# A change to a kernel

A Trainium2 kernel in Tile. Each change is traced through the code before it is run; then its result is given, and at the end why.

## The inputs

From the reference program:

~~~python
D_MODEL = 1024
BATCH = 1
SEQ = 256
DEPTH = 2
CHUNK = 64
N_A_LAYERS = DEPTH // 2
N_B_LAYERS = DEPTH - N_A_LAYERS
A_HEADS = 8
A_KEY_DIM = 128
A_VAL_DIM = D_MODEL // A_HEADS
A_FORGET_DIM = A_HEADS * A_KEY_DIM
A_IN_DIM = 2 * A_FORGET_DIM + 2 * D_MODEL
B_HEADS = 16
B_HEAD_DIM = D_MODEL // B_HEADS
B_DIM = B_HEADS * B_HEAD_DIM
B_PAST_CHUNKS = 8
B_BAND = (B_PAST_CHUNKS + 1) * CHUNK
REL_CLIP = 256
N_REL = REL_CLIP + CHUNK
FFN_DIM = -(-8 * D_MODEL // (3 * 256)) * 256
NORM_EPS = 1e-6
N_MOD = 6
MASK_VALUE = -1e30
MIN_FORGET = 1e-30
DEPTH_2 = 1
N_MIXERS = 4
N_HEADS = 16
GROUP_HEADS = N_HEADS // N_MIXERS
HEAD_DIM = D_MODEL // N_HEADS
GROUP_WIDTH = GROUP_HEADS * HEAD_DIM
MOBA_BLOCK = 256
MOBA_TOPK = 3
NSA_KV_HEADS = 1
NSA_CMP_LEN = 32
NSA_CMP_STRIDE = 16
NSA_CMP_HIDDEN = 2 * HEAD_DIM
NSA_SEL_BLOCK = 64
NSA_SEL_TOPN = 16
NSA_WINDOW = 512
DIFF_QK_DIM = HEAD_DIM // 2
SWA_KV_HEADS = 2
SWA_WINDOW = 128
D_FF = 4 * D_MODEL
CONV_WIDTH = 3
Q_BLOCK = 128
def setup_inputs(seed=0):
    out = dict(first_inputs(seed))
    for name, value in second_inputs(seed + 1).items():
        if name != "x":
            out[name + "_2"] = value
    return out
def setup_inputs(seed=0):
    import zlib
    import numpy as np
    out = dict(_drawn_inputs(seed))
    spreads = {}
    factors = {'norm_mix': 6.692,
     'norm_ffn': 4.598,
     'a_out_norm': 8.0,
     'kv_norm': 8.0,
     'kv_mod_b': 3.176,
     'attn_post_norm_2': 3.529,
     'ffn_pre_norm_2': 3.439,
     'ffn_post_norm_2': 52.672,
     'nsa_cmp_pos_k_2': 54.129,
     'nsa_cmp_b1_k_2': 200.0,
     'nsa_cmp_b1_v_2': 50.388,
     'diff_lambda_q1_2': 6.335,
     'diff_lambda_k1_2': 3.244,
     'diff_lambda_q2_2': 6.954,
     'diff_lambda_k2_2': 4.731,
     'diff_subln_2': 4.637,
     'swa_sinks_2': 117.296,
     'ffn_conv_b_2': 24.36,
     'nsa_cmp_w1_k_2': 3.253,
     'nsa_cmp_w2_k_2': 3.364,
     'nsa_cmp_pos_v_2': 6.331}
    for name, (base, spread) in spreads.items():
        noise = np.random.default_rng([zlib.crc32(name.encode()), seed]).standard_normal(out[name].shape)
        drawn = base * np.exp(spread * noise) if base else spread * noise
        out[name] = jnp.asarray(drawn.astype(out[name].dtype))
    for name, factor in factors.items():
        out[name] = (out[name] * factor).astype(out[name].dtype)
    return out
~~~

## The kernel

This version passes the check below. Parts that the changes do not touch are left out, as marked.

~~~python
import math
from contextlib import ExitStack
import numpy as np
import concourse.bass as bass
import concourse.tile as tile
from concourse import mybir
from concourse._compat import with_exitstack
F32 = mybir.dt.float32
F32R = mybir.dt.float32r
I32 = mybir.dt.int32
AF = mybir.ActivationFunctionType
OP = mybir.AluOpType
AX = mybir.AxisListType
P = 128
# ... lines 15 to 29 left out
def _tables():
# ... lines 31 to 47 left out
    for h in LEVELS[2:]:
        pair.append((si // (2 * h) == ti // (2 * h)) & (si % (2 * h) < h) & (ti % (2 * h) >= h))
    pair.append(si == ti)
# ... lines 51 to 80 left out
        self.fn, self.units, self.cost, self.before = fn, list(units), cost, None
def weave(main, side, start=0.0, end=1.0):
    if not side:
        return list(main)
    total = sum(s.cost for s in main)
    side_total = sum(s.cost for s in side)
    out, done, j, sdone = [], 0.0, 0, 0.0
    for m in main:
        while j < len(side) and done >= total * (start + (end - start) * sdone / side_total):
            out.append(side[j])
            sdone += side[j].cost
            j += 1
        out.append(m)
# ... lines 94 to 97 left out
def kernel_body(ctx: ExitStack, tc: tile.TileContext, x, c, mod_w, mod_b, norm_mix, norm_ffn,
                      ffn_w_in, ffn_w_out, a_w_in, a_w_out, a_lb, a_out_norm, kv_norm, kv_mod_w,
                      kv_mod_b, kv_w, b_w_q, b_w_o, b_rel_bias, final_norm, attn_pre_norm_2,
                      attn_post_norm_2, ffn_pre_norm_2, ffn_post_norm_2, w_in_2, w_out_2,
# ... lines 102 to 107 left out
    PE, DV, SC, GP, SY = nc.tensor, nc.vector, nc.scalar, nc.gpsimd, nc.sync
    PE, DV, SC, GP, SY = [DEV.wrap(e) if DEV else e for e in (PE, DV, SC, GP, SY)]
    cst = ctx.enter_context(tc.tile_pool(name="cst", bufs=1))
    big = ctx.enter_context(tc.tile_pool(name="big", bufs=1))
    wts = ctx.enter_context(tc.tile_pool(name="wts", bufs=1))
    wk = ctx.enter_context(tc.tile_pool(name="wk", bufs=2))
    phase = {}
    ps = ctx.enter_context(tc.tile_pool(name="ps", bufs=1, space=bass.MemoryType.PSUM))
    ctx.enter_context(tc.manual_schedule())
    def slot(i, dt=F32, w=2048):
        return big.tile([P, w], dt, name=f"s{i}", tag=f"s{i}", bufs=1)
    def bank(tag="b", bufs=3):
        return ps.tile([P, 512], F32, name="pb_" + tag, tag=tag, bufs=bufs)
# ... lines 121 to 127 left out
    def ph(w, name, bufs=2, dt=F32, tag=None):
        return phase["p"].tile([P, w], dt, name=name, tag=tag or name, bufs=bufs)
    def small(w, name, bufs=2, dt=F32):
        return wk.tile([P, w], dt, name=name, tag=name, bufs=bufs)
# ... lines 132 to 137 left out
        u.raw = wts.tile([P, UNIT], F32, name="w_raw", tag="w_raw", bufs=RAW_BUFS)[:, :u.k * u.w]
# ... lines 139 to 144 left out
        hi = wts.tile([P, UNIT], F32R, name="w_hi", tag="w_hi", bufs=WT_BUFS)[:, :n]
        lo = wts.tile([P, UNIT], F32R, name="w_lo", tag="w_lo", bufs=WT_BUFS)[:, :n]
# ... lines 147 to 149 left out
        u.hi = hi.rearrange("p (k w) -> p k w", k=u.k)
        u.lo = lo.rearrange("p (k w) -> p k w", k=u.k)
# ... lines 152 to 173 left out
    def run(steps):
# ... lines 175 to 178 left out
        for st in steps:
            pump()
            for u in st.units:
                assert units[pos] is u and state["conv"] > pos
# ... lines 183 to 239 left out
    def out_proj(w, ks, operand, evac, nlast=2):
        box = {}
        def first(i, u):
            if i == 0:
                box["a"] = [acc_bank() for _ in range(4)]
            hi, lo = operand(ks[i])
            acc_pairs(box["a"], u, hi, lo, range(4), i == 0, False)
        n0 = len(ks) - nlast
        def last(*us):
            for j in range(4):
                for i, u in enumerate(us, n0):
                    hi, lo = operand(ks[i])
                    acc_pairs(box["a"], u, hi, lo, [j], False, i == len(ks) - 1)
                evac(j, box["a"][j])
        st = [Step(lambda u, i=i: first(i, u), [unit_row(w, P * ks[i])], 2.6) for i in range(n0)]
        st.append(Step(last, [unit_row(w, P * k) for k in ks[n0:]], 2.6 * nlast))
        return st
# ... lines 257 to 278 left out
    sinks_b = cst.tile([P, 4], F32, name="sinks_b")
# ... lines 280 to 323 left out
    def load_vectors():
        for n, (o, r, ap) in VB.items():
# ... lines 326 to 335 left out
        GP.dma_start(sinks_b, bass.AP(tensor=swa_sinks_2.tensor, offset=swa_sinks_2.offset, ap=[[0, P], [1, 4]]))
    def c_prep():
# ... lines 338 to 341 left out
        DV.tensor_copy(crep, ca[:, :, None].to_broadcast([P, KT, 32]))
    def square(src, w=512):
        sq = small(512, "sq", 3)
        SC.activation(sq[:, :w], src, AF.Square)
        return sq
    def x_sum(b):
        sq = small(512, "sq", 3)
# ... lines 349 to 353 left out
        SC.activation(m, m, AF.Ln, bias=epsc, scale=1.0 / D)
        SC.activation(m, m, AF.Exp, scale=-0.5)
        st0["w", b] = small(256, "nt", 3)[:, 0:P]
        DV.tensor_copy(st0["w", b], m.to_broadcast([P, P]))
    def x_stat():
# ... lines 359 to 361 left out
        st0["r"] = small(512, "rstd", 2)[:, 0:S]
# ... lines 363 to 376 left out
    def rstd_of(st, w=256, name="rstd", bufs=2):
        r = small(512, name, bufs)[:, :w]
        SC.activation(r, st, AF.Ln, bias=epsc, scale=1.0)
        SC.activation(r, r, AF.Exp, scale=-0.5)
# ... lines 381 to 385 left out
    def vec_prep2():
# ... lines 387 to 400 left out
        DV.tensor_scalar(sinks_8, sinks_b, 8.0, None, op0=OP.mult)
# ... lines 402 to 408 left out
    def gemv(w, c0, dst, bias):
        box = {}
        def acc(k, u):
# ... lines 412 to 417 left out
            if k == KT - 1:
                box["s"] = small(256, "gsb", 2)
# ... lines 420 to 422 left out
    def gemv_v(w, c0, dst, bias):
        box = {}
        def acc(k, u):
            if k == 0:
                box["a"] = [ph(512, "lk", 2), ph(512, "lq", 2)]
# ... lines 428 to 432 left out
        def total():
# ... lines 434 to 437 left out
            box["s"] = small(256, "gsb", 2)
# ... lines 439 to 446 left out
        DV.scalar_tensor_tensor(dst, sc, 1.0, gain, op0=OP.add, op1=OP.mult)
# ... lines 448 to 451 left out
    def apply_parts(tag, slots, A, B, rstd, lag=0, k0=0, k1=KT):
        if k0 == 0:
            hi = slot(slots[0], F32R).rearrange("p (k t) -> p k t", k=KT)
            lo = slot(slots[1], F32R).rearrange("p (k t) -> p k t", k=KT)
            ubox[tag] = (hi, lo)
        hi, lo = ubox[tag]
        ts = {}
        for i in range(k0, k1 + 1 + lag):
            if i < k1:
                t = small(256, "nt", 3)
# ... lines 462 to 464 left out
            if k0 <= k < k1:
                if B is None:
                    SC.copy(hi[:, k], ts[k])
                else:
                    SC.activation(hi[:, k], ts[k], AF.Identity, bias=B[:, k:k + 1], scale=1.0)
            k = i - lag - 1
            if k >= k0:
                if B is None:
# ... lines 473 to 518 left out
    def gemv_half(i, h):
        c0 = 128 * (2 * h + 1 - i)
        def acc(n, u):
# ... lines 522 to 529 left out
            if n == 3:
                gbox[i] = small(256, "gsb", 2)[:, 0:P]
# ... lines 532 to 566 left out
    def start_u():
        load_vectors()
        open_phase("hg")
        tab["m"] = ph(12 * P, "mtab", 1, F32R)
        tab["p"] = ph(6 * 32, "pairm", 1, I32)
        SY.dma_start(tab["p"], t_pair)
        tab["raw"] = ph(4096, "x", 2)[:, 0:12 * P]
        SY.dma_start(tab["raw"], t_span)
        SY.dma_start(late, t_late)
    def start_w():
        vec_prep2()
        a = vcol("a_lb")
        z = small(KT, "lbz", 1)
        DV.tensor_sub(z, a, a)
        SC.activation(z, z, AF.Exp)
        r = small(KT, "lbr", 1)
# ... lines 583 to 596 left out
    steps.append(Step(start_hgrn))
    qg = []
    for j in range(4):
        def ev_q(p, j=j):
            SC.activation(T["q"][:, 2 * j:2 * j + 2].rearrange("p k t -> p (k t)"), p, AF.Silu)
        qg.append(lin_A(wa, 256 * j, act("u0"), ev_q, acc_bank))
    for j in range(4):
        def ev_g(p, j=j):
            SC.activation(T["sg"][:, 2 * j:2 * j + 2].rearrange("p k t -> p (k t)"), p, AF.Silu)
        qg.append(lin_A(wa, 3072 + 256 * j, act("u0"), ev_g))
# ... lines 607 to 613 left out
    for j in range(4):
        def ev_f(p, j=j):
            sg = small(512, "sig", 2)
# ... lines 617 to 634 left out
    def hg_lf(p):
        f = T["f"][:, 2 * p:2 * p + 2].rearrange("p k t -> p (k t)")
        l2 = small(512, "sig", 2)
        DV.tensor_scalar(l2, f, 1e-30, 2.0 ** -60, op0=OP.max, op1=OP.min)
        SC.activation(l2, l2, AF.Ln, scale=2.0 ** 60)
# ... lines 640 to 643 left out
    def hg_t(p):
# ... lines 645 to 649 left out
        hi = ph(512, "lfh", 2, F32R)
        lo = ph(512, "lfl", 2, F32R)
# ... lines 652 to 654 left out
    def hg_e(p, h, i):
        if h == 0 and i == 0:
            X[p] = ph(4096, "x", 2).rearrange("p (h l b t) -> p h l b t", h=2, l=8, b=2)
        hi, lo = LF[p]
# ... lines 659 to 679 left out
    def hg_s(p, ls):
        b = acc_bank() if p < 3 else bank()
        if ls == (0,):
            if p < 2:
                AB[p] = ph(512, f"ab{p}", 1)
# ... lines 685 to 687 left out
            A1[p] = ph(256, "a1", 2)
            CB[p] = ph(P, "cb", 2)
# ... lines 690 to 721 left out
        for i, l in enumerate(ls):
            m = tab["p"][:, 32 * (l - 3):32 * (l - 2)]
            DV.copy_predicated(CB[p].rearrange("p (a t) -> p a t", a=4), m[:, None, :].to_broadcast([P, 4, 32]),
# ... lines 725 to 740 left out
    def hg_n(p):
# ... lines 742 to 747 left out
        o = small(512, "sig", 2)
        DV.scalar_tensor_tensor(o, OP_[p], vcol("a_out_norm"), r, op0=OP.mult, op1=OP.mult)
        DV.tensor_mul(o, o, T["sg"][:, 2 * p:2 * p + 2].rearrange("p k t -> p (k t)"))
        hi = T["ohi"][:, 2 * p:2 * p + 2].rearrange("p k t -> p (k t)")
        lo = T["olo"][:, 2 * p:2 * p + 2].rearrange("p k t -> p (k t)")
        SC.copy(hi, o)
        DV.tensor_sub(lo, o, hi.bitcast(F32))
    def S_(f, *a, cost=1.0):
        return Step(lambda: f(*a), [], cost)
    hg = [S_(hg_load), S_(hg_lf, 0), v_steps[0], S_(hg_lf, 1), v_steps[1], S_(hg_t, 0), v_steps[2],
          v_steps[3]]
    es = [[S_(hg_e, p, h, i, cost=0.9) for h in range(2) for i in range(2)] for p in range(4)]
    hg += [es[0][0], es[0][1], v_steps[4], es[0][2], es[0][3], v_steps[5], S_(hg_t, 1)]
    hg += [S_(hg_g, 0, (0,), cost=0.1), S_(hg_g, 0, (1,), cost=0.1), v_steps[6], v_steps[7]]
    def hg_block(p):
        r = []
        for n, ls in enumerate(((0,), (1,), (2,), (3, 4), (5, 6), (7, 8))):
            for l in {0: (2,), 1: (3,), 2: (4, 5), 3: (6, 7)}.get(n, ()):
                r.append(S_(hg_g, p, (l,), cost=0.1))
            r.append(S_(hg_s, p, ls, cost=(0.4, 0.4, 0.4, 1.0, 1.0, 1.0)[n]))
            if p < 3 and n < 4:
                r.append(es[p + 1][n])
            if p < 2 and n == 1:
                r.append(S_(hg_lf, p + 2, cost=0.1))
            if p and n == 1:
                r.append(S_(hg_pv, p - 1, cost=1.9))
            if p and n == 3:
                r.append(S_(hg_n, p - 1, cost=0.9))
        if p < 3:
            r += [S_(hg_g, p + 1, (0,), cost=0.1), S_(hg_g, p + 1, (1,), cost=0.1)]
        if p < 2:
            r.append(S_(hg_t, p + 2, cost=0.5))
# ... lines 780 to 785 left out
    aproj = out_proj(a_w_out[0], list(range(KT)), lambda k: (T["ohi"][:, k], T["olo"][:, k]),
                     residual(lambda: mod(0, 2), stA))
    steps += weave(hg_block(3), aproj[:4]) + [S_(hg_pv, 3), aproj[4], S_(hg_n, 3), aproj[5]] + g05[:8 - NF] + aproj[6:]
    def apply_ffn(tag, slots, layer, stat, off_col):
        def f():
# ... lines 791 to 794 left out
            apply(tag, slots, A, mod(layer, 3), stat["r"])
        return f
    def ffn(w_gate, c_gate, w_up, c_up, w_out, rounds, u, gated, hidden, down, down_last, mid=None):
        HB = {}
        gu = []
        for r in range(rounds):
# ... lines 801 to 807 left out
            gu.append(gate + up)
# ... lines 809 to 817 left out
        for r in range(1, rounds):
            st += gu[r]
            for i in range(2):
                st.append(Step(lambda un, r=r, i=i: dn(r - 1, i, un), [unit_row(w_out, 256 * (r - 1) + P * i)], 2.6))
        st.append(Step(dn_last, [unit_row(w_out, 256 * (rounds - 1) + P * i) for i in range(2)], 5.2))
        return st
    def split_hidden(hid):
        hi = ph(512, "hhi", 2, F32R)
        lo = ph(512, "hlo", 2, F32R)
        SC.copy(hi, hid)
        DV.tensor_sub(lo, hid, hi.bitcast(F32))
        return (hi.rearrange("p (m t) -> p m t", m=2), lo.rearrange("p (m t) -> p m t", m=2))
    def swi_gate(r, g):
        sg = small(512, "sig", 2)
# ... lines 832 to 847 left out
    kv_gemv = [gemv_v(kv_mod_w, D * i, kvmodT[:, 8 * i:8 * i + 8], vcol("kv_mod_b")[:, 8 * i:8 * i + 8])
               for i in range(2)]
    steps += barrier(stA, apply_ffn("f0", (1, 2), 0, stA, 32), g05[8 - NF:8])
    def unit_bias(i):
        rb = b_rel_bias[0]
        n = P if i < 3 else 64
        src = bass.AP(tensor=rb.tensor, offset=rb.offset + (1 + 64 * i) * 16, ap=[[16, n], [D, 1], [1, D]])
        return Unit(1, D, [(0, D, src, 0, n)], raw=True)
    def bias_turn(i, u):
        if i == 0:
            A_["bias"] = ph(4096, "bias", 1).rearrange("p (h c) -> p h c", h=16)
            GP.memset(A_["bias"][0:64, :, 192:256], MASKED)
        n = P if i < 3 else 64
        for s in range(2):
            b = bank()
            PE.matmul(b[P - n:P], lhsT=flip[0:n, P - n:P], rhs=u.raw[0:n, 0, 512 * s:512 * s + 512], start=True,
                      stop=True)
            c0 = 64 * i + 32 * s
            SC.copy(A_["bias"][P - n:P, :, c0:c0 + 32], b[P - n:P].rearrange("p (c h) -> p h c", h=16))
    bias_steps = [Step(lambda u, i=i: bias_turn(i, u), [unit_bias(i)], 0.6) for i in range(4)]
    f0 = ffn(ffn_w_in[0], 0, ffn_w_in[0], FFN, ffn_w_out[0], 11, act("f0"), swi_gate, mul_hidden, down_T,
             down_T_last(residual(lambda: mod(0, 5), stB, True)))
    f0.insert(3, g05[8])
    steps += weave(f0, late_fin(kv_gemv + [gemv_mod(1, 0, gemv_v), gemv_mod(1, 1, gemv_v), bias_steps]), 0.04, 0.96)
    g12 = gemv_mod(1, 2)
    def kv_start():
        r = stB["r"]
        a_col(cols[:, 40:48], vcol("kv_norm"), kvmodT[:, 8:16])
        a_col(cols[:, 48:56], nmix[1], mod(1, 1))
        DV.tensor_mul(cols[:, 64:72], vcol("final_norm"), vcol("attn_pre"))
        apply("kv", (1, 2), cols[:, 40:48], kvmodT[:, 0:8], r)
        v = slot(6)
        A_["v"] = [v[:, 0:D], v[:, D:2 * D]]
    steps += barrier(stB, kv_start, g12[:NF])
    def u1_part(i):
        if i == 0:
            A_["u1"] = apply_parts("u1", (3, 4), cols[:, 48:56], mod(1, 0), stB["r"], 1)
        next(A_["u1"], None)
    u1 = [Step(lambda i=i: u1_part(i), [], 0.1) for i in range(10)]
    kv_v = []
    for j in range(2):
        def ev_v1(pp, j=j):
            for b in range(2):
                SC.copy(A_["v"][b][:, 512 * j:512 * j + 512], pp[b])
        kv_v += lin_B(kv_w, D + 512 * j, act("kv"), ev_v1)
    g14 = gemv_mod(1, 4)
    steps += kv_v[:2]
    qk_steps = []
    for j in range(4):
        def ev_k(p, j=j):
            A_["k", j] = ph(512, "lk", 2)
            SC.copy(A_["k", j], p)
        def ev_q1(p, j=j):
            A_["q", j] = ph(512, "lq", 2)
            SC.activation(A_["q", j], p, AF.Copy, scale=0.125)
        qk_steps.append(lin_A(kv_w, 256 * j, act("kv"), ev_k) + lin_A(b_w_q[0], 256 * j, act("u1"), ev_q1))
    def at_scores(qs, ks, alloc=acc_bank):
        bs = [alloc() for _ in qs]
        for i, (q_, k_) in enumerate(zip(qs, ks)):
            PE.matmul(bs[i][:, 0:P], lhsT=q_[:, 0:P], rhs=k_[:, 0:P], start=True, stop=True)
        for i, (q_, k_) in enumerate(zip(qs, ks)):
            PE.matmul(bs[i][:, P:384], lhsT=q_[:, P:S], rhs=k_, start=True, stop=True)
        return bs
    def add_max(t, mx, i, bs, b0, b1, init=-3e38):
        for blk, (cs, bias) in enumerate(((slice(0, P), b0), (slice(P, 384), b1))):
# ... lines 913 to 919 stand in the diff
                cs = slice(0, P) if b == 0 else slice(P, 384)
# ... lines 921 to 931 stand in the diff
    def scale_rows(t, r):
        for b in range(2):
            for i in range(2):
                cs = slice(0, P) if b == 0 else slice(P, 384)
                GP.tensor_scalar(t[:, i, cs], t[:, i, cs], r[:, 2 * b + i:2 * b + i + 1], 1.0, op0=OP.mult,
                                 op1=OP.mult)
    def transpose_p(t, i, eng=None):
        b = bank()
        for j in range(3):
            PE.transpose(b[:, P * j:P * j + P], t[:, i, P * j:P * j + P], ident)
        pt = ph(384, "pt", 4)
        (eng or SC.copy)(pt, b[:, 0:384])
        return pt
    def pv(o, pt, v0, v1, start, stop):
        PE.matmul(o, lhsT=v0, rhs=pt[:, 0:S], start=start, stop=False, skip_group_check=True)
        PE.matmul(o[:, P:S], lhsT=v1, rhs=pt[:, S:384], start=False, stop=stop, skip_group_check=True)
    def split_pair(o, hi, lo):
        SC.copy(hi, o)
        DV.tensor_sub(lo, o, hi.bitcast(F32))
    def l1_scores(p):
        cs = slice(256 * (p % 2), 256 * (p % 2) + 256)
        bs = at_scores([A_["q", p // 2][64 * e:64 * e + 64, cs] for e in range(2)],
                       [A_["k", p // 2][64 * e:64 * e + 64, cs] for e in range(2)])
        t = ph(768, "att", 4).rearrange("p (i c) -> p i c", i=2)
        mx = small(4, "mx", 3)
        for e in range(2):
            bi = A_["bias"][:, 2 * p + e]
            add_max(t, mx, e, bs, bi[:, P:S], bi)
        scale_rows(t, softmax2(t, mx, 1.0))
        A_["t", p] = t
    def l1_tr(p):
        A_["pt", p] = [transpose_p(A_["t", p], e, DV.tensor_copy if e else None) for e in range(2)]
    def l1_pv(p):
        if p == 0:
            A_["ohi"] = slot(5, F32R).rearrange("p (k t) -> p k t", k=KT)
            A_["olo"] = slot(7, F32R).rearrange("p (k t) -> p k t", k=KT)
        o = bank()
        for e in range(2):
            h = 2 * p + e
            pv(o[64 * e:64 * e + 64, 0:S], A_["pt", p][e], A_["v"][0][:, 64 * h:64 * h + 64],
               A_["v"][1][:, 64 * h:64 * h + 64], True, True)
        split_pair(o[:, 0:S], A_["ohi"][:, p], A_["olo"][:, p])
    def pipeline(items, stages, offsets):
        slots = []
        for i in range(len(items) + max(offsets)):
            sl = []
            for st_, off in reversed(list(zip(stages, offsets))):
                if 0 <= i - off < len(items):
                    sl.append(S_(st_, items[i - off], cost=0.8))
            slots.append(sl)
        return slots
    at = pipeline(list(range(8)), [l1_scores, l1_tr, l1_pv], [0, 2, 3])
    oproj = out_proj(b_w_o[0], list(range(KT)), lambda k: (A_["ohi"][:, k], A_["olo"][:, k]),
                     residual(lambda: mod(1, 2), stC))
    g13 = gemv_mod(1, 3)
    k0 = kv_v[2:4] + qk_steps[0][:2] + qk_steps[1][:2] + qk_steps[0][2:]
    g_side = late_fin([g12[NF:], g13, g14])
    steps += weave(k0, u1, 0.0, 0.6)
    for j in range(1, 4):
        side = g_side[NG * j - NG:NG * j]
        steps += weave(weave(qk_steps[j][2 if j == 1 else 0:], at[2 * j - 2] + at[2 * j - 1]), side)
    g_side = g_side[3 * NG:]
    steps += weave(at[6], kv_v[4:]) + weave(at[7] + at[8], g_side[:-1]) + oproj[:1] + g_side[-1:]
    steps += weave(at[9] + at[10], oproj[1:4]) + oproj[4:]
    g15 = gemv_mod(1, 5)
    steps += barrier(stC, apply_ffn("f1", (1, 2), 1, stC, 56), g15[:NF])
# ... lines 998 to 1000 left out
    B_ = {}
    DQ_SCALE = float(np.float32(32 ** -0.5))
    SL = [_slopes(i) for i in range(4)]
    stE, stF = {}, {}
    def final_residual(j, p):
# ... lines 1006 to 1011 left out
        hi, lo = ubox["b2"]
# ... lines 1013 to 1016 left out
        for k in ks:
            SC.activation(hi[:, k], hT()[:, k], AF.Identity, scale=cols[:, 64 + k:65 + k])
# ... lines 1019 to 1022 left out
        sf = ph(768, "att", 4)[:, 0:512]
        for k in ks:
            SC.activation(sf[:, 256 * (k % 2):256 * (k % 2) + 256], hT()[:, k], AF.Square,
                          scale=vcol("final_norm")[:, k:k + 1])
# ... lines 1027 to 1042 left out
    def b2_scale():
# ... lines 1044 to 1046 left out
        t = small(512, "sig", 2)[:, 0:256]
# ... lines 1048 to 1052 left out
    def b2_cols():
# ... lines 1054 to 1056 left out
        B_["r2c"] = ph(2, "r2c", 1)
# ... lines 1058 to 1063 left out
    def win_units(parts, kk=4):
        us = []
        for i in range(KT // kk):
            pcs, o = [], 0
            for c0, w in parts:
                ap = wi[P * kk * i:P * kk * (i + 1), c0:c0 + w]
                pcs.append((o, w, ap.rearrange("(k p) m -> p k m", p=P)))
                o += w
            us.append(Unit(kk, o, pcs))
# ... lines 1073 to 1104 left out
                        u.hi[:, k], u.lo[:, k], i == 0 and k == 0 and (b == 0 or w > 256), i == 1 and k == 3)
            if i == 1:
                evac(box["p"])
        return [Step(lambda u, i=i: half(i, u), [us[i]], 2.6) for i in range(2)]
    def scaled(dst, src):
        n = src.shape[-1] // S
        DV.tensor_mul(dst.rearrange("p (m t) -> p m t", m=n), src.rearrange("p (m t) -> p m t", m=n),
                      B_["r2"][:, None, :].to_broadcast([P, n, S]))
    def ev_pair(name):
        def f(p):
            scaled(B_[name].rearrange("p m t -> p (m t)"), p[0])
        return f
    def ev_v2(name):
        def f(p):
            for b in range(2):
                SC.activation(B_[name][:, b], p[b], AF.Identity, scale=B_["r2c"][:, b:b + 1])
        return f
    def ev_u5(p):
        scaled(B_["ncc"], p[0][:, 0:256])
        scaled(B_["nks"], p[0][:, 256:512])
        scaled(B_["nkw"], p[1][:, 0:256])
    def ev_sk(p):
        scaled(B_["sk0"], p[0][:, 0:256])
        scaled(B_["sk1"], p[0][:, 256:512])
    def ev_u6(p):
        ev_v2("v6")(p)
        g = ph(24, "gates", 1)
        B_["gates"] = g.rearrange("p (b h j) -> p b h j", b=2, h=4)
        gv = g.rearrange("p (b w) -> p b w", b=2)
        SC.activation(gv, B_["v6"][:, :, 128:140], AF.Exp, scale=-1.0)
        DV.tensor_scalar(g, g, 1.0, None, op0=OP.add)
        DV.reciprocal(g, g)
    p_mq = lin_At([(0, 256)], ev_pair("mq"))
    p_mk = lin_At([(256, 256)], ev_pair("mk"))
    p_mv = lin_Bt([(512, 256)], ev_v2("mv"))
    p_nq = lin_At([(768, 256)], ev_pair("nq"))
    p_u5 = lin_At([(1024, 128), (1152, 64), (1152, 64), (1280, 64), (1280, 64)], ev_u5, 2, acc_bank)
    p_u6 = lin_Bt([(1216, 64), (1344, 76), (2572, 128)], ev_u6)
    p_dq = lin_At([(1420, 256)], ev_pair("dq"))
    p_dk = lin_At([(1676, 256)], ev_pair("dk"))
    p_dv = lin_Bt([(1932, 256)], ev_v2("dv"))
    p_sq = lin_At([(2188, 256)], ev_pair("sq"))
    p_sk = lin_At([(2444, 64), (2444, 64), (2508, 64), (2508, 64)], ev_sk)
    def alibi(key, table, slopes, scale):
        B_["ab", key] = []
        for i in range(2):
            bt = ph(384, "alibi", 4)
            GP.tensor_scalar(bt, table, float(-slopes[i] / np.float32(scale)), 1.0, op0=OP.mult, op1=OP.mult)
            B_["ab", key].append(bt)
    def add_alibi(bs, key, sinks=None):
        t = ph(768, "att", 4).rearrange("p (i c) -> p i c", i=2)
        mx = small(4, "mx", 3)
        for i in range(2):
            bt = B_["ab", key][i]
            add_max(t, mx, i, bs, bt[:, 0:P], bt[:, P:384], -3e38 if sinks is None else sinks[:, i:i + 1])
        return t, mx
    def head_rows(q_, e, n=64):
        return q_[n * e:n * e + n]
    def tr2(key):
        B_["pt", key] = [transpose_p(B_["t", key], e, DV.tensor_copy if e else None) for e in range(2)]
    def finish_pair(o, k):
        split_pair(o, B_["hi"][:, k], B_["lo"][:, k])
    def m_sc(p):
        bs = at_scores([head_rows(B_["mq"][:, p], e) for e in range(2)],
                       [head_rows(B_["mk"][:, p], e) for e in range(2)], bank)
# ... lines 1170 to 1177 stand in the diff
            c0 = 64 * (2 * p + e)
            pv(o[64 * e:64 * e + 64, 0:S], B_["pt", ("m", p)][e], B_["mv"][:, 0, c0:c0 + 64],
               B_["mv"][:, 1, c0:c0 + 64], True, True)
        finish_pair(o[:, 0:S], p)
    def d_sc(p):
        bs = at_scores([head_rows(B_["dq"][:, p], i, 32) for i in range(4)],
                       [head_rows(B_["dk"][:, p], i, 32) for i in range(4)])
# ... lines 1185 to 1195 stand in the diff
            for i in range(2):
                cs = slice(0, P) if b == 0 else slice(P, 384)
                DV.scalar_tensor_tensor(ta[:, i, cs], tb[:, i, cs], rb[:, 2 * b + i:2 * b + i + 1], ta[:, i, cs],
                                        op0=OP.mult, op1=OP.add)
        B_["t", ("d", p)] = ta
    def d_pv(p):
        o = bank("gv", 1)
        for e in range(2):
            c0 = 64 * (2 * p + e)
            pv(o[64 * e:64 * e + 64, 0:S], B_["pt", ("d", p)][e], B_["dv"][:, 0, c0:c0 + 64],
               B_["dv"][:, 1, c0:c0 + 64], True, True)
        B_["do", p] = o
        B_["dsq", p] = square(o[:, 0:S], S)
    def d_norm(p):
        st = bank()
        PE.matmul(st[:, 0:S], lhsT=mean_64, rhs=B_["dsq", p][:, 0:S], start=True, stop=True)
        r = rstd_of(st[:, 0:S])
        t = small(512, "sig", 2)[:, 0:S]
        DV.scalar_tensor_tensor(t, B_["do", p][:, 0:S], cols[:, 72:73], r, op0=OP.mult, op1=OP.mult)
        finish_pair(t, 4 + p)
    def c_x():
        xp = ph(1024, "cx", 1)
        GP.memset(xp, 0.0)
        xp = xp.rearrange("p (l n) -> p l n", l=32)
        B_["xp"] = xp
        xv = B_["ncc"].rearrange("p (n l) -> p l n", l=16)
        for i in range(2):
            DV.tensor_add(xp[:, 16 * i:16 * i + 16, 0:15], xv[:, :, i:i + 15],
                          pos_t[:, 16 * i:16 * i + 16, None].to_broadcast([P, 16, 15]))
        B_["hid"] = [bank("gv", 1), acc_bank()]
    def c_hid(j, u):
        for l in range(8):
            g = l % 4
            for e in range(2):
                PE.matmul(B_["hid"][e][32 * g:32 * g + 32, 0:P], lhsT=B_["xp"][64 * e:64 * e + 64, 8 * j + l, :],
                          rhs=u.raw[64 * e:64 * e + 64, l, :], start=j == 0 and l < 4, stop=j == 3 and l >= 4,
                          tile_position=(64 * e, 32 * g), skip_group_check=True)
    def unit_w1(j):
        u = Unit(8, P, [], raw=True)
# ... lines 1235 to 1245 stand in the diff
        B_["hT"] = ph(32, "chid", 1).rearrange("p (e n) -> p e n", e=2)
        for e, n in enumerate(("b1_k", "b1_v")):
            SC.activation(B_["hT"][:, e, 0:15], B_["hsum"][:, 16 * e:16 * e + 15], AF.Gelu_apprx_tanh, bias=vcol(n))
        exp_tables()
    def c_kv():
        b = bank()
        PE.matmul(b[:, 0:15], lhsT=w2c[:, 0:128], rhs=B_["hT"][:, 0, 0:15], start=True, stop=True)
        PE.matmul(b[0:15, 64:128], lhsT=B_["hT"][:, 1, 0:15], rhs=w2c[:, 128:192], start=True, stop=True)
        B_["kc"] = ph(16, "kc", 1)
        B_["vc"] = ph(64, "vc", 1)
        DV.tensor_copy(B_["kc"][:, 0:15], b[:, 0:15])
        DV.tensor_copy(B_["vc"][0:15], b[0:15, 64:128])
    def c_sc():
        bs = [bank(), bank()]
        for p in range(2):
            for b in range(2):
                for e in range(2):
                    PE.matmul(bs[e][:, 30 * p + 15 * b:30 * p + 15 * b + 15],
                              lhsT=B_["nq"][64 * e:64 * e + 64, p, P * b:P * b + P],
                              rhs=B_["kc"][64 * e:64 * e + 64, 0:15], start=True, stop=True)
        s = ph(120, "csc", 1)
        for e in range(2):
            DV.scalar_tensor_tensor(s[:, 60 * e:60 * e + 60], bs[e][:, 0:60], 0.125, cmp_bias[:, 60 * e:60 * e + 60],
                                    op0=OP.mult, op1=OP.add)
        s8 = s.rearrange("p (g n) -> p g n", g=8)
        m8 = small(8, "m8", 1)
        r8 = small(8, "r8", 1)
        DV.tensor_reduce(m8, s8, axis=AX.X, op=OP.max)
        DV.tensor_sub(s8, s8, m8[:, :, None].to_broadcast([P, 8, 15]))
        SC.activation(s, s, AF.Exp)
        s4 = s.rearrange("p (g b n) -> p g b n", g=4, b=2)
        ok = cmp_ok.rearrange("p (b n) -> p b n", b=2)[:, None].to_broadcast([P, 4, 2, 15])
        DV.tensor_mul(s4, s4, ok)
        DV.tensor_reduce(r8, s8, axis=AX.X, op=OP.add)
        DV.tensor_scalar(r8, r8, 1e-30, None, op0=OP.max)
        DV.reciprocal(r8, r8)
        r4 = r8.rearrange("p (e q b) -> p e q b", e=2, q=2)
        for e in range(2):
            g = B_["gates"].rearrange("p b (q e) j -> p e q b j", e=2)[:, e, :, :, 0]
            DV.tensor_mul(r4[:, e], r4[:, e], g)
        DV.tensor_mul(s8, s8, r8[:, :, None].to_broadcast([P, 8, 15]))
        B_["cp"] = s8
    def c_tr():
        B_["cpt"] = ph(1024, "cpt", 1)
        for e in range(2):
            b = bank()
            for g in range(4):
                PE.transpose(b[0:15, P * g:P * g + P], B_["cp"][:, 4 * e + g, :], ident)
            SC.copy(B_["cpt"][0:15, 512 * e:512 * e + 512], b[0:15])
    def n_sc(it):
        p, j = it
        k_ = B_["nks" if j == 1 else "nkw"]
        bs = at_scores([head_rows(B_["nq"][:, p], e) for e in range(2)], [head_rows(k_, e) for e in range(2)])
        B_["t", ("n", it)] = add_alibi(bs, ("n", p))
# ... lines 1300 to 1306 stand in the diff
        B_["t", ("n", it)] = t
    def n_pv(it):
        p, j = it
        if j == 2:
            B_["no", p] = bank("gv", 1)
        o = B_["no", p]
        c0 = 0 if j == 1 else 64
        for e in range(2):
            pv(o[64 * e:64 * e + 64, 0:S], B_["pt", ("n", it)][e], B_["v6"][:, 0, c0:c0 + 64],
               B_["v6"][:, 1, c0:c0 + 64], j == 2, False)
    def n_end(p):
        o = B_["no", p]
        for e in range(2):
            PE.matmul(o[64 * e:64 * e + 64, 0:S], lhsT=B_["vc"][0:15, :],
                      rhs=B_["cpt"][0:15, 512 * e + 256 * p:512 * e + 256 * p + 256], start=False, stop=True,
                      skip_group_check=True)
        finish_pair(o[:, 0:S], 2 + p)
    def s_sc(p):
        k_ = B_["sk0" if p == 0 else "sk1"]
        bs = at_scores([head_rows(B_["sq"][:, p], e) for e in range(2)], [head_rows(k_, e) for e in range(2)])
# ... lines 1327 to 1334 stand in the diff
            c0 = 140 + 64 * p
            pv(o[64 * e:64 * e + 64, 0:S], B_["pt", ("s", p)][e], B_["v6"][:, 0, c0:c0 + 64],
               B_["v6"][:, 1, c0:c0 + 64], True, True)
        finish_pair(o[:, 0:S], 6 + p)
    def ab_step(it):
        kind, p = it
        if kind == "n":
            p, j = p
            if j == 1:
                return
        n = {"m": 0, "n": 1, "d": 2, "s": 3}[kind]
        alibi((kind, p), window if kind == "s" else causal, SL[n][2 * p:2 * p + 2],
              DQ_SCALE if kind == "d" else 0.125)
    def f2_evac(j, p):
        B_["y", j] = p
        sq = square(p)
        if j == 0:
# ... lines 1352 to 1358 stand in the diff
        st = bank()
        sq_prev = None
        for j in range(4):
            for m in range(2):
                k = 2 * j + m
                t = small(256, "nt", 3)
                DV.scalar_tensor_tensor(t, B_["y", j][:, 256 * m:256 * m + 256], vcol("attn_post")[:, k:k + 1], r,
                                        op0=OP.mult, op1=OP.mult)
                DV.tensor_add(hT()[:, k], hT()[:, k], t)
            sq = square(hT()[:, 2 * j:2 * j + 2].rearrange("p k t -> p (k t)"))
            stat_mm(st, sq, j)
        apply("f2", (1, 2), vcol("ffn_pre"), None, rstd_of(st[:, 0:256]))
    def conv_gate(r, g):
        z = small(512, "sig", 2)
        for m in range(2):
            f = 2 * r + m
            gm, zm = g[:, 256 * m:256 * m + 256], z[:, 256 * m:256 * m + 256]
            SC.activation(zm, gm, AF.Identity, bias=vcol("conv_b")[:, f:f + 1], scale=vc_t[:, 64 + f:65 + f])
            DV.scalar_tensor_tensor(zm[:, 1:256], gm[:, 0:255], vc_t[:, 32 + f:33 + f], zm[:, 1:256], op0=OP.mult,
                                    op1=OP.add)
            DV.scalar_tensor_tensor(zm[:, 2:256], gm[:, 0:254], vc_t[:, f:f + 1], zm[:, 2:256], op0=OP.mult,
                                    op1=OP.add)
        return z
    def conv_gelu(z):
        SC.activation(z, z, AF.Gelu_apprx_tanh)
    def down_B(acc, un, hi, lo, start, tbs=(0, 1), stop=False):
        for b in tbs:
            for i in range(2):
                mm3(acc[2 * b + i], hi[:, P * b:P * b + P], lo[:, P * b:P * b + P],
                    un.hi[:, 0, 512 * i:512 * i + 512], un.lo[:, 0, 512 * i:512 * i + 512], start, stop)
    def down_B_last(acc, us, h):
        exp_tables()
        for b in range(2):
            for f in range(2):
                down_B(acc, us[f], h[0][:, f], h[1][:, f], False, (b,), f == 1)
            ss = small(2, "ss", 2)
            for i in range(2):
                sq = small(512, "sq", 3)
                SC.activation(sq, acc[2 * b + i], AF.Square, accum_out=ss[:, i:i + 1])
            m = small(1, "ms", 2)
            DV.tensor_add(m, ss[:, 0:1], ss[:, 1:2])
            SC.activation(m, m, AF.Ln, bias=epsc, scale=1.0 / D)
            SC.activation(m, m, AF.Exp, scale=-0.5)
            for i in range(2):
                o = ph(512, "ot", 4)
                DV.scalar_tensor_tensor(o, acc[2 * b + i], m, B_["grow"][:, 512 * i:512 * i + 512], op0=OP.mult,
                                        op1=OP.mult)
                DV.tensor_add(o, o, B_["xtok"][b][:, 512 * i:512 * i + 512])
                SY.dma_start(out[0, P * b:P * b + P, 512 * i:512 * i + 512], o)
    def x_tok_step(b, j):
        if j == 0:
            B_.setdefault("xtok", []).append(slot(3 + b)[:, 0:D])
        p = bank("gv", 1)
        for i in range(4):
            PE.transpose(p[:, P * i:P * i + P], hT()[:, 4 * j + i, P * b:P * b + P], ident)
        SC.copy(B_["xtok"][b][:, 512 * j:512 * j + 512], p)
    def grow_load():
# ... lines 1416 to 1448 stand in the diff
    res = [S_(b2_res, j) for j in range(4)]
    for i, (m, sl) in enumerate(zip(main, slots)):
        steps += [m] + sl + (res[i - 14:i - 13] if 14 <= i < 18 else [])
    steps += proj[7:]
    steps.append(Step(f2_start))
    f2 = ffn(ffn_w_gate_2[0], 0, ffn_w_up_2[0], 0, ffn_w_down_2[0], 16, act("f2"), conv_gate, mul_hidden, down_B, down_B_last, conv_gelu)
    steps += weave(f2, [S_(grow_load)] + [S_(x_tok_step, b, j) for b in range(2) for j in range(2)], 0.1, 0.7)
    load_early()
    run(steps)
    phase["cm"].__exit__(None, None, None)
_INS = ["x", "c", "mod_w", "mod_b", "norm_mix", "norm_ffn", "ffn_w_in", "ffn_w_out", "a_w_in", "a_w_out",
        "a_lb", "a_out_norm", "kv_norm", "kv_mod_w", "kv_mod_b", "kv_w", "b_w_q", "b_w_o", "b_rel_bias",
        "final_norm", "attn_pre_norm_2", "attn_post_norm_2", "ffn_pre_norm_2", "ffn_post_norm_2", "w_in_2",
        "w_out_2", "nsa_cmp_pos_k_2", "nsa_cmp_w1_k_2", "nsa_cmp_b1_k_2", "nsa_cmp_w2_k_2",
        "nsa_cmp_pos_v_2", "nsa_cmp_w1_v_2", "nsa_cmp_b1_v_2", "nsa_cmp_w2_v_2", "diff_lambda_q1_2",
        "diff_lambda_k1_2", "diff_lambda_q2_2", "diff_lambda_k2_2", "diff_subln_2", "swa_sinks_2",
        "ffn_w_gate_2", "ffn_w_up_2", "ffn_conv_w_2", "ffn_conv_b_2", "ffn_w_down_2"]
def kernel(**inputs):
    import concourse.bacc as _bacc
    from concourse.bass_utils import run_bass_kernel_spmd
    nc = _bacc.Bacc("TRN2", target_bir_lowering=False, num_devices=1)
    arrays, aps = {}, []
    host = [(n, np.ascontiguousarray(inputs[n])) for n in _INS]
    host += list(zip(("t_early", "t_span", "t_pair", "t_late"), _tables()))
    for n, a in host:
        name = f"in_{n}_dram"
        arrays[name] = np.ascontiguousarray(a)
        aps.append(nc.dram_tensor(name, a.shape, mybir.dt.from_np(a.dtype), kind="ExternalInput").ap())
    out = nc.dram_tensor("out_0_dram", (1, S, D), F32, kind="ExternalOutput").ap()
    with tile.TileContext(nc) as tc:
        kernel_body(tc, *aps, out)
    r = run_bass_kernel_spmd(nc, [arrays], core_ids=[0])
    return r.results[0]["out_0_dram"]
~~~

## The check

Each version is built for the chip and then run in the instruction-level simulator with its race detector on. The run must end, and the outputs must be finite and agree with the reference within bounds. A version can fail by a data race, a semaphore race, a deadlock, NaN or inf, wrong values, a read of memory that it has not written, or a refusal by the build. The simulator fills memory that was never written with NaN and refuses most reads of bytes that still belong to an earlier tile. Tile gives a tile its slot at its first write; tiles of one tag take their slots in the order in which the code first writes them, while other ready work may be reordered; a deadlock over slots is found when the kernel is built.

## Change 1, to the kernel above

~~~diff
--- before.py
+++ after.py
@@ -913,7 +913,9 @@
             DV.tensor_tensor_reduce(t[:, i, cs], bs[i][:, cs], bias, op0=OP.add, op1=OP.max, scale=1.0, scalar=init,
                                     accum_out=mx[:, 2 * blk + i:2 * blk + i + 1])
     def softmax2(t, mx, scale, sinks=None):
-        sm = small(4, "sm", 3)
+        return softmax_inv(softmax_exp(t, mx, scale, sinks))
+    def softmax_exp(t, mx, scale, sinks=None):
+        sm = small(4, "sm", 4)
         DV.tensor_scalar(mx, mx, -scale, None, op0=OP.mult)
         for b in range(2):
             for i in range(2):
@@ -921,11 +923,16 @@
                 cc = 2 * b + i
                 SC.activation(t[:, i, cs], t[:, i, cs], AF.Exp, bias=mx[:, cc:cc + 1], scale=scale,
                               accum_out=sm[:, cc:cc + 1])
+        se = None
         if sinks is not None:
             se = small(4, "se", 2)
-            DV.tensor_add(se.rearrange("p (b i) -> p b i", b=2), mx.rearrange("p (b i) -> p b i", b=2),
-                          sinks[:, None, :].to_broadcast([P, 2, 2]))
+            for b in range(2):
+                DV.tensor_add(se[:, 2 * b:2 * b + 2], mx[:, 2 * b:2 * b + 2], sinks)
             SC.activation(se, se, AF.Exp)
+        return sm, se
+    def softmax_inv(s):
+        sm, se = s
+        if se is not None:
             DV.tensor_add(sm, sm, se)
         DV.reciprocal(sm, sm)
         return sm
@@ -1170,8 +1177,11 @@
         B_["t", ("m", p)] = add_alibi(bs, ("m", p))
     def m_ex(p):
         t, mx = B_["t", ("m", p)]
-        scale_rows(t, softmax2(t, mx, 0.125))
-        B_["t", ("m", p)] = t
+        B_["t", ("m", p)] = t, softmax_exp(t, mx, 0.125)
+    def ms_fin(kind, p):
+        t, s = B_["t", (kind, p)]
+        scale_rows(t, softmax_inv(s))
+        B_["t", (kind, p)] = t
     def m_pv(p):
         o = bank()
         for e in range(2):
@@ -1185,11 +1195,13 @@
         B_["t", ("d", p)] = add_alibi([bs[0], bs[2]], ("d", p)) + add_alibi([bs[1], bs[3]], ("d", p))
     def d_ex(p):
         ta, ma, tb, mb = B_["t", ("d", p)]
-        ra = softmax2(ta, ma, DQ_SCALE)
-        rb = softmax2(tb, mb, DQ_SCALE)
+        B_["t", ("d", p)] = ta, tb, softmax_exp(ta, ma, DQ_SCALE), softmax_exp(tb, mb, DQ_SCALE)
+    def d_fin(p):
+        ta, tb, sa, sb = B_["t", ("d", p)]
+        scale_rows(ta, softmax_inv(sa))
+        rb = softmax_inv(sb)
         DV.tensor_scalar(rb, rb, neg_lam, None, op0=OP.mult)
-        scale_rows(ta, ra)
-        B_["t", ("d", p)] = (ta, tb, rb)
+        B_["t", ("d", p)] = ta, tb, rb
     def d_mix(p):
         ta, tb, rb = B_["t", ("d", p)]
         for b in range(2):
@@ -1235,11 +1247,15 @@
         for e, w in ((0, nsa_cmp_w1_k_2), (1, nsa_cmp_w1_v_2)):
             u.pieces.append((0, P, w[0, 8 * j:8 * j + 8].rearrange("l d f -> d l f"), 64 * e, 64 * e + 64))
         return u
+    def c_copy():
+        for e in range(2):
+            g = ph(P, "cg", 2)
+            DV.tensor_copy(g, B_["hid"][e][:, 0:P])
+            B_["hid"][e] = g
     def c_sum():
         b = bank()
         for e in range(2):
-            g = ph(P, "cg", 2)
-            DV.tensor_copy(g, B_["hid"][e][:, 0:P])
+            g = B_["hid"][e]
             PE.matmul(b[:, 16 * e:16 * e + 15], lhsT=g, rhs=pick15, start=True, stop=True)
         B_["hsum"] = b
     def c_act():
@@ -1300,7 +1316,11 @@
     def n_ex(it):
         p, j = it
         t, mx = B_["t", ("n", it)]
-        r = softmax2(t, mx, 0.125)
+        B_["t", ("n", it)] = t, softmax_exp(t, mx, 0.125)
+    def n_fin(it):
+        p, j = it
+        t, s = B_["t", ("n", it)]
+        r = softmax_inv(s)
         r2 = r.rearrange("p (b i) -> p b i", b=2)
         DV.tensor_mul(r2, r2, B_["gates"][:, :, 2 * p:2 * p + 2, j])
         scale_rows(t, r)
@@ -1327,8 +1347,7 @@
         B_["t", ("s", p)] = add_alibi(bs, ("s", p), sinks_8[:, 2 * p:2 * p + 2])
     def s_ex(p):
         t, mx = B_["t", ("s", p)]
-        scale_rows(t, softmax2(t, mx, 0.125, sinks_b[:, 2 * p:2 * p + 2]))
-        B_["t", ("s", p)] = t
+        B_["t", ("s", p)] = t, softmax_exp(t, mx, 0.125, sinks_b[:, 2 * p:2 * p + 2])
     def s_pv(p):
         o = bank("gv", 1)
         for e in range(2):
@@ -1352,7 +1371,7 @@
             stF["p"] = bank()
         stF[j] = sq
         stat_lag(j, [stF])
-    proj = out_proj(w_out_2[0], [2, 3, 6, 7, 4, 0, 5, 1], lambda k: (B_["hi"][:, k], B_["lo"][:, k]), f2_evac, 1)
+    proj = out_proj(w_out_2[0], [2, 3, 4, 5, 6, 7, 0, 1], lambda k: (B_["hi"][:, k], B_["lo"][:, k]), f2_evac, 1)
     def f2_start():
         stat_lag(4, [stF])
         r = rstd_of(stF["p"][:, 0:256])
@@ -1416,33 +1435,36 @@
         B_["grow"] = ph(D, "grow", 1)
         GP.dma_start(B_["grow"], bass.AP(tensor=ffn_post_norm_2.tensor, offset=ffn_post_norm_2.offset,
                                          ap=[[0, P], [1, D]]))
-    items = [("n", (0, 2)), ("n", (0, 1)), ("n", (1, 2)), ("n", (1, 1)), ("s", 0), ("s", 1), ("d", 0), ("d", 1),
+    items = [("n", (0, 2)), ("n", (0, 1)), ("n", (1, 2)), ("n", (1, 1)), ("d", 0), ("d", 1), ("s", 0), ("s", 1),
              ("m", 0), ("m", 1)]
     f_sc = {"m": m_sc, "d": d_sc, "n": n_sc, "s": s_sc}
     f_ex = {"m": m_ex, "d": d_ex, "n": n_ex, "s": s_ex}
+    f_fin = {"m": lambda p: ms_fin("m", p), "d": d_fin, "n": n_fin, "s": lambda p: ms_fin("s", p)}
     f_pv = {"m": m_pv, "d": d_pv, "n": n_pv, "s": s_pv}
-    main = p_sq + p_sk + p_dq + p_dk + p_dv + p_mq + p_mk + p_mv + proj[:7]
+    main = p_dq + p_dk + p_dv + p_sq + p_sk + p_mq + p_mk + p_mv + proj[:7]
     slots = [[] for _ in range(len(main))]
     for i, it in enumerate(items):
         kind, p = it
         if kind == "n" and p[1] == 2:
             slots[2 * i + 4].append(S_(f_pv[kind], p))
             slots[2 * i + 6].append(S_(f_pv[kind], (p[0], 1)))
-            slots[2 * i + 8].append(S_(n_end, p[0]))
+            slots[2 * i + 7].append(S_(n_end, p[0]))
         elif kind != "n":
-            slots[min(2 * i + 4, 21)].append(S_(f_pv[kind], p))
+            slots[2 * i + 4 + (kind in "ds")].append(S_(f_pv[kind], p))
         if kind == "d":
-            slots[2 * i + 2].append(S_(d_mix, p))
-            slots[2 * i + 6].append(S_(d_norm, p))
-        slots[2 * i + 3 if i < 9 else 20].append(S_(tr2, it))
+            slots[2 * i + 3].append(S_(d_mix, p))
+            slots[2 * i + 7].append(S_(d_norm, p))
+        slots[2 * i + 3 + (kind == "d")].append(S_(tr2, it))
         slots[2 * i].append(S_(f_sc[kind], p))
         if i < 9:
             slots[2 * i].append(S_(ab_step, items[i + 1]))
         slots[2 * i + 1].append(S_(f_ex[kind], p))
+        slots[2 * i + 2].insert(0, S_(f_fin[kind], p))
     hid = [Step(lambda u, j=j: c_hid(j, u), [unit_w1(j)], 0.6) for j in range(4)]
     slots[0].insert(0, hid[3])
-    for i, f in ((1, c_sum), (2, c_act), (3, c_kv), (5, c_sc), (7, c_tr)):
-        slots[i].append(S_(f))
+    slots[0].insert(1, S_(c_copy))
+    for i, f in ((1, c_sum), (2, c_act), (3, c_kv), (5, c_sc), (6, c_tr)):
+        slots[i].insert(0, S_(f))
     steps += [Step(b2_start)] + p_u5[:1] + [Step(b2_scale)] + p_u5[1:2] + [Step(b2_cols)] + p_u5[2:]
     steps += p_nq[:1] + [S_(c_x), S_(ab_step, items[0])] + p_nq[1:] + hid[:1] + p_u6[:1] + hid[1:2] + p_u6[1:]
     steps += hid[2:3]
~~~

### Trace

1. Hunks, in order.
 - `softmax2` becomes `softmax_exp` plus `softmax_inv`. Tag `sm` goes from 3 to 4 buffers, and the `se` add becomes two [P, 2] adds.
 - `m_ex`, `s_ex`, `n_ex` and `d_ex` stop after the exponentials. `ms_fin`, `n_fin` and `d_fin` do the rest.
 - `c_copy` takes the two `cg` copies out of `c_sum`.
 - `proj` uses k order [2, 3, 4, 5, 6, 7, 0, 1].
 - `items` puts d before s, and `main` starts with dq, dk, dv, then sq, sk.
 - The slot numbers of pv, n_end, mix, norm, tr2 and c_tr move. `fin` is inserted at the front of slot 2i+2.

2. Does every slot index exist? `main` has eight projections of two steps each, plus `proj[:7]`, giving 23 slots, 0 to 22. The last item, m1 (i=9), has sc 18, ex 19, fin 20, tr2 21 and pv 22. Index 22 is the last legal one. Among the other large indices are norm of d1 at 10+7=17, pv of s1 at 14+5=19 and pv of m0 at 16+4=20. All exist.

3. The slot lists, built by hand in insertion order:
 - 0: hid3, c_copy, sc n02. 1: c_sum, ex n02. 2: c_act, fin n02, sc n01, ab n1.
 - 3: c_kv, tr n02, ex n01. 4: fin n01, pv n02, sc n12. 5: c_sc, tr n01, ex n12.
 - 6: c_tr, fin n12, pv n01, sc n11, ab d0. 7: n_end0, tr n12, ex n11.
 - 8: fin n11, pv n12, sc d0, ab d1. 9: tr n11, ex d0.
 - 10: fin d0, pv n11, sc d1, ab s0. 11: n_end1, mix d0, ex d1.
 - 12: fin d1, tr d0, sc s0, ab s1. 13: pv d0, mix d1, ex s0.
 - 14: fin s0, tr d1, sc s1, ab m0. 15: norm d0, pv d1, tr s0, ex s1.
 - 16: fin s1, sc m0, ab m1. 17: norm d1, pv s0, tr s1, ex m0.
 - 18: fin m0, sc m1. 19: pv s1, tr m0, ex m1. 20: fin m1, pv m0. 21: tr m1. 22: pv m1.
 For every item the order is sc, ex, fin, (mix), tr2, pv, so the tuple under `B_["t", ...]` has the form that each unpacking expects: two entries for n, m and s, four for `d_fin`, three for `d_mix`, and a plain tile for `tr2`.

4. Are the projections written before use? Step i of `main` precedes slot i. dq and dk end at main 3 and sc d0 is in slot 8. dv ends at 5 and pv d0 is in 13. sq and sk end at 9 and sc s0 is in 12. mq and mk end at 13 and sc m0 is in 16. mv ends at 15 and pv m0 is in 20. All hold.

5. Does `proj` read finished heads? main 16 reads k=2 (slot 7), 17 reads 3 (slot 11), 18 reads 4 (norm d0, 15), 19 reads 5 (norm d1, 17), 20 reads 6 (pv s0, 17), 21 reads 7 (pv s1, 19), 22 reads 0 (pv m0, 20), and `proj[7:]` reads 1 after slot 22. The tight pair is k=0: slot 20 precedes main 22. `unit_row(w, P * ks[i])` follows the same list, so weights and operands match.

6. Tag `gv` has one bank. Its tenants are hid[0] until c_copy (slot 0), n02 from 4 to n_end0 in 7, n12 from 8 to n_end1 in 11, d0 from 13 to norm in 15, d1 from 15 to norm in 17, then s0 in 17 and s1 in 19. In slot 15 norm d0 stands before pv d1, because i=4 appends before i=5; in slot 17 norm d1 stands before pv s0. No circular wait.

7. Accumulator banks: does d_sc, which takes four, meet a holder? hid[1] is released in slot 0 by c_copy, before sc n02. s1 is the last `acc_bank` user, in slot 14, and `add_max` reads it there; `out_proj` takes its four at main 16. The default allocator of `lin_At` is left out, but formerly d_sc in slots 12 and 14 also stood between two halves of a 256-wide projection, so slots 8 and 10 ask for the same number.

8. Tag `b`, three banks. hsum lives from slot 1 to c_act in slot 2, with at most one projection bank beside it. c_sc takes two in slot 5, after main 5 evacuated dv. c_tr in slot 6 takes one at a time beside sq's bank. m_sc takes two in slots 16 and 18, with no projection open. Within three.

9. Tag `att`, four buffers, in first-write order n02, n01, n12, n11, d0a, d0b, d1a, d1b, s0, s1, m0, m1. In slot 8 d0a and d0b replace n02 and n01, transposed in 3 and 5. In slot 10 d1a and d1b replace n12 (tr 7) and n11 (tr 9). In slot 12 s0 replaces d0b, last read by mix in 11; d0a's last reader is tr d0 in 12. Does sc s0 come first? No: i=4 appends tr2 before i=6 appends sc. s1 replaces d0a, last read by tr d0 in 12. m0 and m1 replace d1b (mix 13) and d1a (tr 14). Closed.

10. Small tags. `sm`: d0 takes two in 9, and rb is last read by mix d0 in 11, which precedes ex d1; d1's pair is done by mix in 13, before ex s0. At most two are live in four. `mx`: at most two of three, since the last reads are in ex. `se`: written in 13 and 15, read in 14 and 16. `pt`: s0's pair from 15 to 17 is consumed before tr s1 in the same slot, so at most two are live. `alibi`: n1's pair is last read by sc n11, before ab d0 in slot 6; d0's pair is read in 8, before ab s0 in 10.

11. `dsq` in tag `sq` (three buffers) now lives from 13 to 15 and from 15 to 17, with res steps between. `b2_res` is left out; formerly the d pv-to-norm spans of two slots also enclosed res steps 16 and 17, so the count between does not grow.

12. Values. `se[:, 2b:2b+2]` = mx + sinks with mx at index 2b+i equals the old broadcast form, and the operands are plain SBUF [P, 2] fp32 on VectorE. mx is already scaled by -scale there. `d_fin` negates rb by `neg_lam` before mix. `n_fin` multiplies by gates, written by `ev_u6` before `main`. The in-place GpSimd scaling ends before VectorE's mix or the PE transposes through Tile's tracked accesses. `c_copy` reads the hid banks after hid3, whose j=3 sets stop, and both `cg` buffers stay until c_sum.

13. c_tr writes `cpt` in slot 6 and n_end0 reads it in slot 7; `vc` is written in slot 3. Space grows by one [P, 4] buffer. The allocation of the `B_` projection tiles is left out: dq, dk and dv are now written at main 1, 3 and 5, and whether they share a tag with something live then cannot be seen.

14. No fault shows. The riskiest new access is the reuse of the d0 pair's `att` buffers by s0 in slot 12 and s1 in slot 14, closed by mix d0 in 11 and by `slots[2 * i + 3 + (kind == "d")].append(S_(tr2, it))`, which puts tr d0 in 12. The remaining doubt is the unseen tile placement. The forecast is a pass.

Verdict before the run: it passes the check (chance of passing: 88 in 100).

### Result

The version passed the check.

## Why change 1 passed

A near version deadlocked:

~~~text
DeadlockException: Deadlock detected!
Tile pb_gv_10217 (needed by I-10218, InstMatmult from kernel.py::946) is waiting for a slot of tag 'gv' of pool 'ps' (bufs=1); all of that tag's slots are held by pb_gv_10147.
Tile w_raw_10270 (needed by I-10271, InstDMACopy from kernel.py::142) is waiting for a slot of tag 'w_raw' (without tag= or offset=, a tile's tag is its name) of pool 'wts' (bufs=7); all of that tag's slots are held by w_raw_10021, w_raw_10074, w_raw_10136, w_raw_10215, w_raw_9837, w_raw_9904, w_raw_9958.
If the tiles on a line above must be live at the same time, raise bufs= for their tag or give some of them another tag.
  line 1478, in kernel: with tile.TileContext(nc) as tc:
~~~

From that version to this one (the hunks that bear on the fault; 9 others are left out):

~~~diff
--- before.py
+++ after.py
@@ -1431,7 +1451,7 @@
             slots[2 * i + 7].append(S_(n_end, p[0]))
         elif kind != "n":
-            slots[2 * i + 4 + (kind == "d")].append(S_(f_pv[kind], p))
+            slots[2 * i + 4 + (kind in "ds")].append(S_(f_pv[kind], p))
         if kind == "d":
-            slots[2 * i + 2].append(S_(d_mix, p))
+            slots[2 * i + 3].append(S_(d_mix, p))
             slots[2 * i + 7].append(S_(d_norm, p))
         slots[2 * i + 3 + (kind == "d")].append(S_(tr2, it))
~~~

The easiest break is the single bank of tag `gv`. `d_pv(1)` takes it in slot 2*5+5 = 15, and `d_norm(1)` reads it last in slot 2*5+7 = 17. `s_pv(0)` also needs that bank. Here `slots[2 * i + 4 + (kind in "ds")]` puts it in 2*6+5 = 17. The i=5 pass has already appended `d_norm`, so the norm's read precedes the new tile's first matmul. `s_pv(1)` lands in 19, after `finish_pair` of s0.

The near version added the extra slot only for `kind == "d"`. Its `s_pv(0)` therefore stood in slot 16, one slot before the norm that frees the bank. The message shows this shape: `pb_gv_10217`, needed by an InstMatmult, waits while `pb_gv_10147` holds the only slot. The message does not name the owners; they are likely s0's and d1's outputs. The seven held `w_raw` tiles are likely the weight stream backed up behind the blocked step.

The rule comes from the check's text, the message and the kernel's `tc.manual_schedule()`: tiles of one tag are first written in code order and each engine issues its instructions in the order written, so with one buffer a holder whose last reader stands behind the next tenant's first write on the same engine, or depends on work that does, never frees the slot. The build finds this, so nothing reaches a chip.

The trace in hindsight. The forecast was right. Step 6 decided it, with "norm d1 stands before pv s0" in slot 17; step 3 supplied the order.

Step 5 is false in "The tight pair is k=0". That gap runs from slot 20 to main 22, while k=1 is written in slot 22 and read by `proj[7:]` immediately after.

Step 8's "with no projection open" is false for slots 16 and 18: `proj` is open from main 16, on four `acc_bank` banks.

Step 11's "the count between does not grow" is false for d1. Before the change, d1's span ran from slot 18 to 20 and enclosed no res step; now it runs from 15 to 17 and encloses the two after slots 15 and 16. Only the largest count, two, is unchanged.

Steps 7, 11 and 13 rested partly on left-out lines. The pass settles their slot and placement doubts for the build and simulator only.

To carry over. When items of a software pipeline are reordered around a tag with one buffer, list each tenant's first write and last reader by slot and by append order within the slot, and check that every last reader precedes the next first write.
